# A change to a kernel

A Trainium2 kernel in raw Bass. Each change is traced through the code before it is run; then its result is given, and at the end why.

## The inputs

From the reference program:

~~~python
D_MODEL = 1024
BATCH = 1
SEQ = 512
DEPTH = 2
DEC_BATCH = 8
DEC_SEQ = 8
PAST_LEN = 1024
PAGE_SIZE = 128
N_A_LAYERS = DEPTH // 2
N_B_LAYERS = DEPTH - N_A_LAYERS
RET_HEADS = 4
RET_DK = D_MODEL // RET_HEADS
RET_DV = 2 * D_MODEL // RET_HEADS
RET_CHUNK = 128
NSA_HEADS = 16
NSA_GROUPS = 4
HEADS_PER_GROUP = NSA_HEADS // NSA_GROUPS
HEAD_DIM = D_MODEL // NSA_HEADS
CMP_BLOCK = 32
CMP_STRIDE = 16
CMP_HIDDEN = HEAD_DIM
SEL_BLOCK = 64
N_SELECT = 16
N_LOCAL = 2
WINDOW = 512
Q_BLOCK = 64
D_FF = 2816
ROPE_THETA = 10000.0
EPS = 1e-6
NEG = -1e30
BIG = 1e9
N_ROWS = 4
kernel_name = 'yoco_retnet_nsa_macaron_step'
~~~

The reference program's inputs, by name, type and shape:

~~~text
x_prompt: float32 [1, 512, 1024]
x_sample: float32 [8, 8, 1024]
state_ret: float32 [1, 8, 4, 256, 512]
cache_kv: float32 [80, 128, 4, 4, 64]
cache_win: float32 [8, 512, 2, 4, 64]
page_table: int32 [8, 8]
ffn_norm: float32 [2, 2, 1024]
ffn_w_in: float32 [2, 2, 1024, 5632]
ffn_w_out: float32 [2, 2, 2816, 1024]
ret_norm: float32 [1, 1024]
ret_w_in: float32 [1, 1024, 6144]
ret_w_out: float32 [1, 2048, 1024]
kv_norm: float32 [1024]
kv_w: float32 [1024, 1536]
k_norm: float32 [3, 64]
cmp_w1: float32 [2, 2048, 64]
cmp_b1: float32 [2, 64]
cmp_w2: float32 [2, 64, 64]
cmp_pe: float32 [2, 32, 64]
nsa_norm: float32 [1, 1024]
nsa_w_in: float32 [1, 1024, 1072]
q_norm: float32 [1, 64]
nsa_w_out: float32 [1, 1024, 1024]
~~~

## The kernel

This version passes the check below. Parts that the changes do not touch are left out, as marked.

~~~python
from contextlib import ExitStack
import numpy as np
import concourse.bass as bass
from concourse import mybir
ALU = mybir.AluOpType
ACT = mybir.ActivationFunctionType
AX_X = mybir.AxisListType.X
F32 = mybir.dt.float32
F32R = mybir.dt.float32r
I32 = mybir.dt.int32
ds = bass.ds
P = 128
D = 1024
KT = D // P
PT, SB, SQ = 512, 8, 8
ST = SB * SQ
NT = PT + ST
HALF = NT // 2
FF = 2816
FT = FF // P
FH = FT // 2
RH, DK, DV = 4, 256, 512
# ... lines 23 to 25 left out
PAST, PAGE, NPHYS = 1024, 128, 80
NPG = PAST // PAGE
SEL = 64
NSEL = PAST // SEL
NC_P, NC_S = 31, 63
WIN = 512
# ... lines 32 to 34 left out
UA = KT * P
UB = FH * P
FFN_UNITS, FFN_USES = 2 * (2 * FH + KT), 2 * (FH + KT // 2)
RU, RU0, RU1 = 16, 9, 8
STAGES = ["ffn0", "ret", "ffn1", "kv", "ffn2", "nsa", "ffn3"]
UNITS = {"ret": RH * RU, "kv": 12, "nsa": 18}
USES = {"ret": (RH * RU0, RH * RU1), "kv": (5, 4), "nsa": (8, 8)}
def running(count):
    at, out = 0, {}
# ... lines 44 to 47 left out
U0, _ = running(lambda s: UNITS.get(s, FFN_UNITS))
# ... lines 49 to 51 left out
class Chain:
    def __init__(self, eng, sem):
        self.eng, self.sem, self.base, self.n = eng, sem, 0, 0
    def step(self, ins):
        ins.then_inc(self.sem, 1)
        self.n += 1
    def wait(self):
        self.eng.wait_ge(self.sem, self.base + self.n)
    def link(self, ins):
        self.step(ins)
        self.wait()
# ... lines 63 to 69 left out
def trunk_program(nc, a, o):
    with ExitStack() as ctx:
        def sb(stack, name, shape, dt=F32):
            return stack.enter_context(nc.sbuf_tensor(name, shape, dt))
        def sem(name):
            return ctx.enter_context(nc.semaphore(name))
# ... lines 76 to 81 left out
        ones_v, rot, ident, same = (mats[:, i, :] for i in range(4))
# ... lines 83 to 85 left out
        xf = sb(ctx, "x_normed", [P, 2, NT])
# ... lines 87 to 89 left out
        pgt = sb(ctx, "page_table", [1, SB * NPG], I32)
        rb = sb(ctx, "stats_broadcast", [P, 2, 5, P])
# ... lines 92 to 109 left out
        with kvp:
            k_t = sb(kvp, "k_T", [P, 4, NT])
            v_tok = sb(kvp, "v_tok", [P, 5, 512])
# ... lines 113 to 118 left out
            with ExitStack() as s:
                xh_f, xl_f = sb(s, "xh_f", [P, KT, NT], F32R), sb(s, "xl_f", [P, KT, NT], F32R)
                hh, hl = sb(s, "hh", [P, FH, NT], F32R), sb(s, "hl", [P, FH, NT], F32R)
                sg = sb(s, "silu_gate", [P, NT])
                hf = sb(s, "h_full", [P, NT])
            with ExitStack() as s:
                kraw = sb(s, "kv_raw", [P, 8, NT])
                parts_k = sb(s, "head_parts_k", [P, 4, NT])
                pg0 = sb(s, "cmp_pages_0", [P, NPG, 512])
# ... lines 128 to 131 left out
                with ExitStack() as s2:
                    xh_k = sb(s2, "xh_k", [P, KT, NT], F32R)
                    xl_k = sb(s2, "xl_k", [P, KT, NT], F32R)
                pages_in = [pg0, sb(s, "cmp_pages_1", [P, NPG, 512])]
# ... lines 136 to 140 left out
            with ExitStack() as s:
# ... lines 142 to 144 left out
                kp = sb(s, "k_pages", [P, NPG, 2, PAGE])
                cmask = sb(s, "cmp_mask", [P, 2, 4, NC_P])
                smask = sb(s, "new_key_mask", [P, SB, 64])
                wmask = sb(s, "window_mask", [P, 8])
                iot = sb(s, "block_numbers", [P, 14])
                ovl = sb(s, "overlap", [NC_S, 14])
                vp = sb(s, "v_pages", [P, NPG, 256])
                with ExitStack() as s2:
                    xh_n = sb(s2, "xh_n", [P, KT, NT], F32R)
                    xl_n = sb(s2, "xl_n", [P, KT, NT], F32R)
                    parts_n = sb(s2, "head_parts_n", [P, 4, NT])
                    sel_e = sb(s2, "gate_rows", [ST, SB, P])
                    sel_m = sb(s2, "gate_mask", [P, 48])
                    gw = sb(s2, "gates_by_row", [P, SB, 48])
                ah, al = sb(s, "ah", [P, KT, NT], F32R), sb(s, "al", [P, KT, NT], F32R)
                with ExitStack() as s2:
                    cm_r = sb(s2, "unit_and_causal", [P, 2, P], F32R)
                    pr = sb(s2, "probs", [P, 2, 2, PT])
                    prt = sb(s2, "probs_T", [P, 2, 2, PT])
                    c64 = sb(s2, "cmp_stats", [P, 2, 64])
                    vcr = sb(s2, "vc_by_tile", [P, 256])
                    stat = sb(s2, "att_stats", [P, 2, 2, 2])
                    sums = sb(s2, "att_sums", [P, 4, 2])
                    ls = sb(s2, "att_gates", [P, 2, 2])
                with ExitStack() as s2:
                    kw = sb(s2, "k_window", [P, 2, WIN])
                    vw = sb(s2, "v_window", [P, 4, 256])
# ... lines 172 to 178 stand in the diff
                    sst2 = sb(s2, "sample_stats", [P, 16])
# ... lines 180 to 187 stand in the diff
                    for t in (oh_r, ol_r))
        pm, og = xf, sq[:, :, 0:DV]
        rb_flat = rb.rearrange("p a i d -> p (a i d)")
        ssb = rb_flat[:, 0:5 * P].rearrange("p (c i) -> p c i", c=5)
        qm = rb_flat[:, 5 * P:9 * P].rearrange("p (t b j i) -> p t b j i", t=2, b=2, j=4)
        def padded(t):
            first = rq[:, t, PT:PT + 1]
            return bass.AP(first.tensor, first.offset, [first.ap[0], [2 * SQ, 4], [1, 32]])
        rb_rows = rb.rearrange("p a i d -> p (a i) d")
        pct = [over_resting(atab, P, KT), over_resting(rb_rows, P, KT)]
        pc = prt.rearrange("p a g c -> p (a g c)")
        pc_valid = pc.rearrange("p (b c) -> p b c", c=32)[:, :, 0:NC_P]
        q_flat, v_flat = q.rearrange("p t c -> p (t c)"), v_tok.rearrange("p t c -> p (t c)")
        kps = [kp[:, :, :, :], q_flat[:, 0:NPG * 2 * PAGE].rearrange("p (j g c) -> p j g c", j=NPG, g=2)]
        kps_flat = [kp.rearrange("p j g c -> p j (g c)"),
                    q_flat[:, 0:NPG * 2 * PAGE].rearrange("p (j c) -> p j c", j=NPG)]
        vps = [vp[:, :, :], q_flat[:, 2048:2048 + NPG * 256].rearrange("p (j c) -> p j c", j=NPG)]
        kws = [kw[:, :, :], v_flat[:, 0:2 * WIN].rearrange("p (g c) -> p g c", g=2)]
        vws = [vw[:, :, :], v_flat[:, 1024:2048].rearrange("p (k c) -> p k c", k=4)]
        ps = ctx.enter_context(nc.psum_tensor("ps", [P, 8, 512], F32))
# ... lines 208 to 215 left out
        phase = sem("phase_done")
# ... lines 217 to 224 left out
        consts = [(gain, "gain"), (mats, "mats"), (mcol, "mcol"), (causal, "causal"), (pgt, "pt")]
# ... lines 226 to 228 left out
        def barrier(eng, n):
            eng.drain().then_inc(phase, 1)
            eng.wait_ge(phase, 4 * n)
        def split_high(act, u, slot, size, after=True):
# ... lines 233 to 235 left out
            act.activation(wh[:, slot, 0:size], wf[:, slot, 0:size], ACT.Copy).then_inc(hi_ready, 1)
# ... lines 237 to 240 left out
        def add_squares(dve, ready, n_ready, used, n_used, slot):
# ... lines 242 to 244 left out
            dve.tensor_tensor(r[:, :], r[:, :], sq[:, slot, :], ALU.add).then_inc(used, 1)
# ... lines 246 to 249 left out
        def square(act, m, k, slot, row):
# ... lines 251 to 253 left out
            act.activation(row, x[:, ds(k, 1), :].rearrange("p o c -> p (o c)"), ACT.Square).then_inc(sq_ready, 1)
        def add_square(dve, m, j, slot):
            q_ = roots_before(m)
            first = isinstance(j, int) and j == 1
# ... lines 258 to 263 left out
        def by_token_pe(pe, n, bank=7):
# ... lines 265 to 268 left out
        def by_token_act(act, n, bank=7):
            act.wait_ge(rt_sum, rt_before(n) + 1)
            act.activation(rt[:, 0:4], ps[:, bank, 0:4], ACT.Copy).then_inc(rt_ready, 1)
            act.activation(rt[0:ST, 4:5], ps[0:ST, bank, 4:5], ACT.Copy).then_inc(rt_ready, 1)
# ... lines 273 to 275 left out
        def high(act, xh, g0, k):
            act.activation(xh[:, k, :], x[:, k, :], ACT.Copy, scale=gain[:, g0 + k:g0 + k + 1]).then_inc(xh_ready, 1)
        def norm_act(act, n, m, xh, g0):
# ... lines 279 to 286 left out
            else:
                s = STAGES[m]
                act.wait_ge(w_used, U0[s])
# ... lines 290 to 363 left out
        def ffn_pe(pe, f, s, n, m):
            for h in range(2):
# ... lines 366 to 378 left out
                pe.wait_ge(h_ready, FH * (2 * f + h + 1))
                take_block(pe, ub + 22, 0, f0 + FH)
                for k in range(FH):
                    if k == FH - 1:
                        pe.wait_ge(h_ready, 1 + FH * (2 * f + h + 1))
# ... lines 384 to 388 left out
        def ffn_act(act, ca, f, s, n, m, last):
            stored(act, f)
            norm_act(act, n, m, xh_f, G_FFN + 8 * f)
            for h in range(2):
# ... lines 393 to 399 left out
                def outs(i, more=True):
# ... lines 401 to 404 left out
                    if end:
                        for k in range(1 if last_i else 2):
                            act.wait_ge(free[k], (F0, F1)[k][s] + 15 * h + FH + i + 1)
                            first = isinstance(i, int) and i == k == 0
# ... lines 409 to 419 left out
        def ffn_dve(dve, cv, f, s, n, m, last):
            stored(dve, f)
            norm_dve(dve, cv, n, m, xh_f, xl_f, G_FFN + 8 * f)
            for h in range(2):
                ub, f0, f1 = U0[s] + 30 * h, F0[s] + 15 * h, F1[s] + 15 * h
                def pair(j, size):
                    u = ub + 2 * j
                    dve.wait_ge(w_used, u + 1)
                    if not (isinstance(j, int) and f == h == j == 0):
                        dve.wait_ge(h_ready, 1 + FH * (2 * f + h) + j)
# ... lines 430 to 432 left out
                    dve.wait_ge(sg_ready, FH * (2 * f + h) + j + 1)
# ... lines 434 to 437 left out
                    dve.tensor_tensor(hl[:, ds(j, 1), :], hf[:, :].unsqueeze(1),
                                      hh[:, ds(j, 1), :].bitcast(F32), ALU.subtract).then_inc(h_ready, 1)
# ... lines 440 to 481 left out
        def past(eng, s, n):
            if n > 0:
                eng.wait_ge(s, n)
# ... lines 485 to 488 left out
        def head_pe(pe, h):
            u0, a0, a1 = head_at(h)
            more = h + 1 < RH
# ... lines 492 to 512 left out
            def scores(c):
                b = S_BANK[c]
                c0, m = TILES[c]
                for t in range(2):
                    asks = rq[:, t, c0:c0 + m] if c < 4 else padded(t)
                    pe.matmul(ps[0:m, b, 0:P], rk[:, t, c0:c0 + m], asks, start=(t == 0), stop=(t == 1))
                for t in range(2):
                    mm = pe.transpose(ps[0:m, b, P + P * t:2 * P + P * t], rk[:, t, c0:c0 + m], ident)
                mm.then_inc(s_done, 1)
# ... lines 522 to 618 left out
        def ret_act(act, ca):
            norm_act(act, N_RET, 1, xh_r, G_RET)
            def taken(u, slot, to):
                act.wait_ge(w_used, u + 1)
                act.activation(wide(to), bank2(2 * slot), ACT.Copy).then_inc(free[slot], 1)
# ... lines 624 to 628 left out
        def head_act(act, h, taken):
            u0, a0, a1 = head_at(h)
            more = h + 1 < RH
# ... lines 632 to 638 left out
            act.activation(rv[0:ST, 4, :], ps[0:ST, 0, :], ACT.Copy, scale=rt[0:ST, 4:5]).then_inc(free[0], 1)
            for t in range(4):
                act.activation(rv[:, t, :], ps[:, 4 + t, :], ACT.Copy, scale=rt[:, t:t + 1]).then_inc(v_ready, 1)
            act.wait_ge(v_ready, 4 * h + 4)
            act.activation(rvh[:, :, :], rv[:, 0:4, :], ACT.Copy).then_inc(vh_ready, 1)
# ... lines 644 to 647 left out
            def copied(n, slot):
# ... lines 649 to 651 left out
                act.activation(on[:, slot, :], ps[:, 7, :], ACT.Copy).then_inc(o_copied, 1)
# ... lines 653 to 656 left out
            def high(c):
                act.wait_ge(og_mid, 5 * h + c + 1)
                c0, m = TILES[c]
                act.activation(oh_r[:, :, c0:c0 + m], og[:, c % 2, 0:4 * m].rearrange("p (v m) -> p v m", v=4),
                               ACT.Copy).then_inc(og_high, 1)
# ... lines 662 to 694 left out
        def head_dve(dve, cv, h):
            u0, a0, a1 = head_at(h)
            more = h + 1 < RH
# ... lines 698 to 702 left out
            def scores(n):
                c = ORDER[n]
                b = S_BANK[c]
                dve.wait_ge(s_done, 5 * h + n + 1)
                m = TILES[c][1]
                dec = rdec if c < 4 else rsdec
                cv.step(dve.tensor_tensor(ssb[0:m, c, :], ps[0:m, b, 0:P], dec[:, h, :], ALU.mult))
                keys = ps[0:m, b, P:3 * P]
                if c == 4:
                    for n in range(4):
                        ins = dve.tensor_scalar(km[:, n, :], keys, rcol[0:m, 1 + n, h:h + 1], None, ALU.mult)
                        if n < 3:
                            cv.step(ins)
                    ins.then_inc(sk_ready, 1)
                else:
                    cv.link(dve.tensor_scalar(kth[:, c, :], keys, rcol[:, 0, h:h + 1], None, ALU.mult))
                    dve.scalar_tensor_tensor(ktl[:, c, :], keys, rcol[:, 0, h:h + 1],
                                             kth[:, c, :].bitcast(F32), ALU.mult, ALU.subtract
                                             ).then_inc(sk_ready, 1)
            def carried(c):
# ... lines 723 to 727 left out
                else:
                    dve.wait_ge(o_done, 6 * h + 2 + c)
                    dve.scalar_tensor_tensor(state[:, :, :], state[:, :, :], rcol[:, 5, h:h + 1], two,
                                             ALU.mult, ALU.add).then_inc(st_done, 1)
# ... lines 732 to 765 left out
            def updated(odd, t, bank):
                dve.wait_ge(up_done, 4 * h + 2 * odd + t + 1)
                dve.scalar_tensor_tensor(sst[:, :, t, :], sst[:, :, t, :], rcol[:, 6, h:h + 1],
                                         ps[:, bank:bank + 4, :], ALU.mult, ALU.add).then_inc(up_new, 1)
# ... lines 770 to 811 left out
            dve.tensor_tensor(on[:, 2, :], on[:, 2, :], ps[:, 7, :], ALU.add).then_inc(o_added, 1)
# ... lines 813 to 820 left out
            for i in range(4):
                u = u0 + 10 + 2 * more + i
                for k in range(2):
# ... lines 824 to 830 left out
                    dve.tensor_tensor(t, t, bank2(2 * k), ALU.add).then_inc(free[k], 1)
# ... lines 832 to 903 left out
        def item_sums_pe(pe, j, bank, form=BY_TOKEN):
# ... lines 905 to 910 left out
        def item_spread_pe(pe, j, b0, b1, form=BY_TOKEN):
            pe.wait_ge(hq_wide, j + 1)
            past(pe, hq_out, j)
            for t, (c0, m) in enumerate(form[0]):
                out = ps[:, b0, c0:c0 + m] if c0 < 512 else ps[:, b1, 0:m]
                mm = pe.matmul(out, rb[0:m, j % 2, t, :], ident[0:m, 0:m], start=True, stop=True)
# ... lines 917 to 922 left out
        def item_square_act(act, j, raw, n=NT):
            past(act, hq_sum, j - 1)
            act.activation(sq[:, j % 2, 0:n], raw, ACT.Square).then_inc(hq_sq, 1)
        def item_root_act(act, j, bank, form=BY_TOKEN):
# ... lines 927 to 932 left out
        def item_widen_dve(dve, cv, j):
            dve.wait_ge(hq_root, 2 * j + 2)
            past(dve, hq_spread, j - 1)
            cv.link(dve.reciprocal(st[:, j % 2, :, :], st[:, j % 2, :, :]))
            dve.tensor_copy(rb[:, j % 2, :, :].rearrange("p i (w d) -> p i w d", w=2),
                            st[:, j % 2, :, :].unsqueeze(3).to_broadcast([P, 5, 2, DH])).then_inc(hq_wide, 1)
        def item_normed_dve(dve, cv, j, b0, b1, raw, col, part, form=BY_TOKEN):
            dve.wait_ge(hq_spread, j + 1)
            past(dve, hq_rot, j - 1)
# ... lines 942 to 945 left out
            past(dve, hq_out, j)
        def item_cos_dve(dve, cv, j, part):
            cv.step(dve.tensor_tensor(part[:, 2, :], part[:, j % 2, :], atab[:, 0, :], ALU.mult))
        def item_out_dve(dve, cv, j, b0, b1, part, out):
            dve.wait_ge(hq_rot, j + 1)
            past(dve, hq_out, j)
            for b, cols, at in BY_TOKEN[2]:
                cv.step(dve.tensor_tensor(part[:, 3, cols], ps[:, (b0, b1)[b], at], atab[:, 1, cols], ALU.mult))
            cv.wait()
            dve.tensor_tensor(out, part[:, 2, :], part[:, 3, :], ALU.add).then_inc(hq_out, 1)
            dve.wait_ge(hq_out, j + 1)
        def past_cos_dve(dve, cv, j, part, nc_, n):
# ... lines 958 to 960 left out
            cv.step(dve.tensor_tensor(rows(part[:, 2, 0:n]), rows(part[:, j % 2, 0:n]), table, ALU.mult))
        def past_out_dve(dve, cv, j, bank, part, nc_, n, out):
# ... lines 963 to 965 left out
            past(dve, hq_out, j)
            table = ctab[:, 1, 0:nc_].unsqueeze(1).to_broadcast([P, n // nc_, nc_])
            cv.step(dve.tensor_tensor(rows(part[:, 3, 0:n]), rows(ps[:, bank, 0:n]), table, ALU.mult))
            cv.wait()
            dve.tensor_tensor(out, part[:, 2, 0:n], part[:, 3, 0:n], ALU.add).then_inc(hq_out, 1)
# ... lines 971 to 976 stand in the diff
            sem(n) for n in ("cmp_product", "cmp_next_ready", "cmp_hidden_ready", "cmp_gelu_ready",
                             "kc_product", "vc_product", "kc_raw_ready", "vc_taken"))
        UK, N_KV = U0["kv"], 3
        KV_BARRIER, ATT_BARRIER = 1, 2
# ... lines 981 to 985 left out
        def chunks_of(e):
            return (NC_P, 32) if batch_of(e) is None else (NC_S, 64)
        def kv_pe(pe):
            first_pair_pe(pe, UK, (F0["kv"], F1["kv"]), xh_k, xl_k, 3)
            item_sums_pe(pe, 0, 6)
            for i in range(2, 8):
# ... lines 992 to 995 left out
                unit_pe(pe, UK + i, i % 2, (F0, F1)[i % 2]["kv"] + i // 2, KT, xh_k, xl_k, between)
# ... lines 997 to 1006 left out
                elif i == 5:
                    pe.wait_ge(kv_tabs, 16 * 5)
            pe.wait_ge(free[0], F0["kv"] + 4)
# ... lines 1010 to 1021 left out
                                           start=(k == 0 and n == 0), stop=(k == KT - 1 and n == 2))
                mm.then_inc(w_used, 1)
            barrier(pe, KV_BARRIER)
            def hidden(e):
                b = batch_of(e)
# ... lines 1027 to 1033 stand in the diff
                        if b is None:
                            rhs, ch = xp[:, v, :, t, :], 32
                        else:
                            rhs, ch = pages_in[b % 2][:, :, v * 256:(v + 1) * 256].rearrange(
                                "p j (g t c) -> p t g j c", g=G, t=8)[:, t], 64
                        mm = pe.matmul(ps[:, SLOTS[e % 2][v], 0:G * ch], w1[:, v, t, :], rhs,
                                       start=(t == 0), stop=(t == 7))
                    mm.then_inc(cp_h, 1)
            def out(e):
                nc_, _ = chunks_of(e)
                pe.wait_ge(cp_ge, 2 * e + 2)
                past(pe, ck_ready, e)
                past(pe, vc_taken, e)
# ... lines 1047 to 1073 left out
        def kv_act(act, ca):
            norm_act(act, N_KV, 3, xh_k, G_KV)
            for i in range(8):
                split_high(act, UK + i + 2, i % 2, UA)
                if i < 4:
                    act.wait_ge(free[i % 2], (F0, F1)[i % 2]["kv"] + 1 + i // 2)
# ... lines 1080 to 1083 left out
            act.activation(cb[:, :, 0], ps[DH:P, 4, 1:4:2], ACT.Copy).then_inc(pos_ready, 1)
# ... lines 1085 to 1088 left out
            act.activation(v_tok[0:ST, 4, :], ps[0:ST, 0, :], ACT.Copy, scale=rt[0:ST, 4:5]).then_inc(free[0], 1)
# ... lines 1090 to 1092 left out
            barrier(act, KV_BARRIER)
            def taken(e):
                row = 0 if batch_of(e) is None else batch_of(e) + 1
                n = 2 * chunks_of(e)[0]
                act.wait_ge(cp_kc, e + 1)
                act.activation(ck[:, row, 0:n], ps[:, 2, 0:n], ACT.Copy).then_inc(ck_ready, 1)
            for e in range(N_CMP):
                nc_, ch = chunks_of(e)
                for v in range(2):
                    act.wait_ge(cp_h, 2 * e + v + 1)
# ... lines 1103 to 1121 left out
        def kv_dve(dve, cv):
# ... lines 1123 to 1138 left out
            dve.tensor_tensor(cb[:, :, 1], cb[:, :, 1], gain[0:DH, G_B1:G_B1 + 2], ALU.add
# ... lines 1140 to 1142 left out
            barrier(dve, KV_BARRIER)
            for par in range(2):
                for g in range(2):
                    for v in range(2):
                        src = kraw[g * DH:(g + 1) * DH, 2 * v:2 * v + 2, 0:PT].rearrange(
# ... lines 1148 to 1151 left out
            def taken(e):
                b, (nc_, _) = batch_of(e), chunks_of(e)
                out_v = vc_p[:, :] if b is None else vc_s[:, b, :]
# ... lines 1155 to 1162 left out
            for e in range(N_CMP):
                nc_, ch = chunks_of(e)
                for v in range(2):
                    dve.wait_ge(cp_p1, 2 * e + v + 1)
                    dve.tensor_tensor(
# ... lines 1168 to 1170 left out
                        ALU.add).then_inc(cp_hid, 1)
# ... lines 1172 to 1184 left out
        def kv_pool(pool, cg):
            pool.wait_ge(free[0], F0["kv"])
            pool.wait_ge(free[1], F1["kv"])
            for t, name in ((atab, "atab"), (ctab, "ctab")):
                pool.dma_start(t[:], a[name]).then_inc(kv_tabs, 16)
            for t, name in ((w1, "w1"), (w2, "w2"), (pe_t, "pe")):
                pool.dma_start(t[:], a[name]).then_inc(kv_tabs, 16)
            def batch(b, s, products=None):
# ... lines 1193 to 1199 stand in the diff
            batch(0, 0)
            pool.wait_ge(free[0], F0["kv"] + 4)
            pool.wait_ge(free[1], F1["kv"] + 4)
            pool.dma_start(o["kv_fm"][:, 0:4, :], kraw[:, 0:4, :]).then_inc(kv_sent, 16)
            barrier(pool, KV_BARRIER)
            pool.dma_start(o["kv_fm"][:, 4:8, :], k_t[:, :, :]).then_inc(kv_sent, 16)
            pool.dma_start(o["kv_tok"][:, 0:4, :], v_tok[:, 0:4, :]).then_inc(kv_sent, 16)
            pool.dma_start(o["kv_tok"][0:ST, 4, :], v_tok[0:ST, 4, :]).then_inc(kv_sent, 16)
            batch(1, 1)
# ... lines 1209 to 1214 stand in the diff
        gate_ready, gsel_done, gs_ready = sem("gates_ready"), sem("gate_rows_done"), sem("sample_gates_ready")
        gs_mid, gate_tabs = sem("gates_masked"), sem("gate_tables_in")
        def q_pe(pe):
            first_pair_pe(pe, UN, (F0["nsa"], F1["nsa"]), xh_n, xl_n, 5)
            item_sums_pe(pe, I_Q, 6)
# ... lines 1220 to 1249 left out
            for b in range(SB):
                mm = pe.matmul(ps[:, 2, 48 * b:48 * b + 48], sel_e[:, b, :], gt[0:ST, 4, :],
# ... lines 1252 to 1309 left out
        def past(eng, s, n):
            if n > 0:
                eng.wait_ge(s, n)
        def half(g):
            return slice(DH * g, DH * (g + 1))
        def att_pe(pe):
            def scores(n):
                t, i, j = part(n)
                past(pe, a_exp, n - 1)
                if n == 0:
                    pe.wait_ge(m_ready, 2)
                w = P * (i + 1)
                k = t // 4 + 2 * j
                for g in range(2):
                    pe.matmul(ps[:, 2 * j + g, 0:w], q[half(g), t, i * P:(i + 1) * P], k_t[half(g), k, 0:w],
                              start=True, stop=False, skip_group_check=True)
                for g in range(2):
                    mm = pe.matmul(ps[:, 2 * j + g, i * P:w], cm_r[:, 0, :], cm_r[:, 1, :], start=False,
                                   stop=True, skip_group_check=True)
                mm.then_inc(a_s, 1)
# ... lines 1330 to 1338 left out
            def values(n):
                t, i, j = part(n)
                pe.wait_ge(a_ptv, n + 1)
                pe.wait_ge(a_pta, n + 1)
                if i == j == 0:
                    past(pe, a_o, t - 1)
                def to(g):
                    return ps[half(g), 6 + t % 2, i * P:(i + 1) * P]
                def group(g):
                    return (2 * (t // 4) + g) * DH
                if j == 0:
                    rows = slice(32 * i, 32 * i + 32)
                    for g in range(2):
                        pe.matmul(to(g), vcr[rows, group(g):group(g) + DH], pct[g][rows, t, :], start=True,
                                  stop=False, skip_group_check=True)
                for k in range(i + 1):
                    for g in range(2):
                        c0 = 256 * j + group(g)
                        mm = pe.matmul(to(g), v_tok[:, k, c0:c0 + DH], prt[:, n % 2, g, k * P:(k + 1) * P],
                                       start=False, stop=(j == 1 and k == i), skip_group_check=True)
                mm.then_inc(a_v, 1)
# ... lines 1360 to 1384 left out
        def att_act(act, ca):
            def probs(n):
# ... lines 1387 to 1401 left out
            def high(t):
                act.wait_ge(a_v, 8 * t + 8)
                act.activation(ah[:, t, 0:PT], ps[:, 6 + t % 2, :], ACT.Copy).then_inc(a_high, 1)
            act.activation(cm_r[:, 0, :], ident, ACT.Copy).then_inc(m_ready, 1)
            act.activation(cm_r[:, 1, :], causal[:, :], ACT.Copy).then_inc(m_ready, 1)
            act.wait_ge(c_x, 1)
            act.activation(pc_valid, pc_valid, ACT.Exp, scale=SCALE).then_inc(c_e, 1)
# ... lines 1409 to 1420 left out
        def att_dve(dve, cv):
# ... lines 1422 to 1426 left out
            def scaled(n):
# ... lines 1428 to 1432 left out
                for g in range(2):
                    row = pr[:, j, g, 0:P * (i + 1)]
# ... lines 1435 to 1482 left out
        def att_pool(pool, cg):
# ... lines 1484 to 1486 left out
            for i in range(4):
                ins = pool.tensor_copy(vcr[32 * i:32 * i + NC_P, :], vc_p[:, :])
                if i < 3:
                    cg.link(ins)
# ... lines 1491 to 1497 left out
        N_IN = 16 * (NPG + 1)
        smp_tabs, win_sent, qa_ready, qb_ready = (sem(n) for n in (
            "sample_tables_in", "window_sent", "block_diagonal_ready", "batch_q_ready"))
        (pc_s, pc_x, pc_e, pc_p, pc_t, c_ti, c_tp, c_imp, c_v, c_o) = (sem(f"past_cmp_{n}") for n in (
            "scores", "shifted", "exp", "probs", "turned", "importance_taken", "probs_taken", "importance",
            "values", "o_ready"))
        (b_s, b_mx, b_exp, b_t1, b_t1v, b_t1a, b_v1, b_t2, b_t2v, b_t2a, b_v2, b_o, b_ot) = (
            sem(f"sample_{n}") for n in (
                "scores", "max", "exp", "turned1", "taken1_v", "taken1_a", "values1", "turned2", "taken2_v",
                "taken2_a", "values2", "o_ready", "o_turned"))
        def smp_pe(pe):
# ... lines 1509 to 1520 left out
            for b in range(SB):
                mm = pe.transpose(ps[0:NC_S, 2 + b // 4, b % 4 * P:(b % 4 + 1) * P], pcs[:, b, :], ident)
# ... lines 1523 to 1528 left out
            for b in range(SB):
                for g in range(G):
                    mm = pe.matmul(ps[32 * g:32 * g + 32, 0, b * DH:(b + 1) * DH], prob_t[:, b, 32 * g:32 * g + 32],
                                   vc_s[:, b, g * DH:(g + 1) * DH], start=True, stop=True, tile_position=(0, 32 * g))
            mm.then_inc(c_v, 1)
            pe.wait_ge(c_o, 1)
            def scores(b, s, turn):
                pe.wait_ge(qb_ready, b + 1)
                pe.wait_ge(kin[s], N_IN * (turn + 1))
                pe.nop(nofuse=True)
                for h in range(2):
                    for g in range(2):
                        pe.matmul(ps[64 * g:64 * g + 64, h, :], qb[:, s, g, :], kps[s][:, 4 * h:4 * h + 4, g, :],
                                  start=True, stop=True)
                for g in range(2):
# ... lines 1544 to 1553 stand in the diff
                    mm = pe.matmul(ps[32 * g:32 * g + 32, 5, n * DH:(n + 1) * DH], probs[:, 32 * g:32 * g + 32],
                                   keys[:, g * DH:(g + 1) * DH], start=first, stop=last, skip_group_check=True,
                                   tile_position=(0, 32 * g))
# ... lines 1557 to 1589 stand in the diff
                    batch(2 * bp + s, s, bp)
            batch(SB - 2, 0, SB // 2 - 1)
            batch(SB - 1, 1, SB // 2 - 1, False)
            pe.wait_ge(b_o, 1 + SB)
            for b in range(SB):
                mm = pe.transpose(ps[0:DH, b // 4, b % 4 * P:(b % 4 + 1) * P], oa[:, b, :], ident)
            mm.then_inc(b_ot, 1)
        def smp_act(act):
            act.wait_ge(pc_x, 1)
            act.activation(pcs[:, :, :], pcs[:, :, :], ACT.Exp, scale=SCALE).then_inc(pc_e, 1)
# ... lines 1600 to 1620 stand in the diff
            dve.wait_ge(smp_tabs, 16 * 4)
            def over(t, n):
                return t.unsqueeze(2).to_broadcast([P, SB, n])
            dve.wait_ge(pc_s, 1)
            first = ps[:, 5, 0:SB * NC_S].rearrange("p (b c) -> p b c", b=SB)
            cv.link(dve.tensor_reduce(cst[:, 0, :], first, AX_X, ALU.max))
            dve.tensor_tensor(pcs[:, :, :], first, over(cst[:, 0, :], NC_S), ALU.subtract).then_inc(pc_x, 1)
            dve.wait_ge(pc_e, 1)
            cv.link(dve.tensor_reduce(cst[:, 1, :], pcs[:, :, :], AX_X, ALU.add))
# ... lines 1630 to 1639 left out
            cv.link(dve.tensor_reduce(cst[:, 1, :], dtmp[:, 1], AX_X, ALU.max))
            cv.link(dve.tensor_tensor(dtmp[:, 0], numbers, over(cst[:, 1, :], 14), ALU.is_equal))
            cv.link(dve.tensor_scalar(drop[:, :, 1:15], dtmp[:, 0], NEG, None, ALU.mult))
            dve.wait_ge(c_v, 1)
            cv.link(dve.tensor_tensor(oa[:, :, :], ps[:, 0, :].rearrange("p (b c) -> p b c", b=SB), over(gs[:, :, 0], DH),
# ... lines 1645 to 1651 stand in the diff
                past = slc[:, 0:PAST].rearrange("p (s t) -> p s t", s=NSEL)
# ... lines 1653 to 1660 stand in the diff
            def batch(b, more=True):
# ... lines 1662 to 1676 stand in the diff
                dve.scalar_tensor_tensor(to, ps[:, 5, DH:2 * DH], sst2[:, 15:16], to, ALU.mult, ALU.add
                                         ).then_inc(b_o, 1)
            maxima(0)
            cv.loop(SB - 1, 2 + 6 + 1, batch)
            batch(SB - 1, False)
            dve.wait_ge(b_ot, 1)
            for g in range(2):
                cv.step(dve.tensor_copy(
# ... lines 1685 to 1687 left out
            cv.link(dve.tensor_copy(ah[:, :, PT:NT], os_))
            cv.step(dve.tensor_tensor(al[:, :, PT:NT], os_, ah[:, :, PT:NT].bitcast(F32), ALU.subtract))
        def diagonal_pool(pool, cg):
            cg.link(pool.memset(qbd, 0.0))
            for g in range(2):
                rows = slice(g * DH, (g + 1) * DH)
                for t in range(2):
                    ins = pool.tensor_copy(
                        qbd[rows, :, t, 32 * g:32 * g + 32].rearrange("p b (h q) -> p h b q", h=HG),
                        q[rows, t * HG:(t + 1) * HG, PT:NT].rearrange("p h (b q) -> p h b q", b=SB))
                    ins.then_inc(qa_ready, 1)
                pool.wait_ge(qa_ready, 2 * g + 2)
        def values_pool(pool, b, s):
            for j in range(NPG):
# ... lines 1702 to 1711 stand in the diff
            values_pool(pool, 1, 1)
            pool.dma_start(vws[1], a["win_v"][1]).then_inc(vin[1], 16)
            def batch(b, s):
                pool.wait_ge(b_s, 1 + b + 1)
                pool.nop(nofuse=True)
                diagonal(b + 2, s)
                pool.wait_ge(b_v1, b + 1)
                pool.nop(nofuse=True)
                values_pool(pool, b + 2, s)
                pool.wait_ge(b_v2, 1 + b + 1)
                pool.nop(nofuse=True)
                pool.dma_start(vws[s], a["win_v"][ds(b + 2, 1)].rearrange("o p g c -> p (o g) c")
                               ).then_inc(vin[s], 16)
            with pool.Fori(0, SB // 2 - 1) as bp:
                for s in range(2):
                    batch(2 * bp + s, s)
        def smp_sp(sp):
            def pages(b, s):
                for j in range(NPG):
                    page = sp.value_load(pgt[0:1, ds(b * NPG + j, 1)], min_val=0, max_val=NPHYS - 1)
                    sp.dma_start(kps_flat[s][:, j], a["pages_k"][ds(page, 1)].rearrange("o p c -> p (o c)")
                                 ).then_inc(kin[s], 16)
            sp.wait_ge(phase, 4 * ATT_BARRIER)
            pages(0, 0)
            sp.wait_ge(phase, 4 * (ATT_BARRIER + 1))
            for s in range(2):
                if s:
                    pages(1, 1)
                sp.dma_start(kws[s], a["win_k"][s]).then_inc(kin[s], 16)
            with sp.Fori(1, SB // 2) as bp:
                for s in range(2):
                    sp.wait_ge(b_s, 2 * bp + s)
                    sp.nop(nofuse=True)
                    pages(2 * bp + s, s)
                    sp.dma_start(kws[s], a["win_k"][ds(2 * bp + s, 1)].rearrange("o p g c -> p (o g) c")
# ... lines 1747 to 1770 left out
        def nsa_dve(dve, cv):
# ... lines 1772 to 1778 left out
            for i in range(8):
# ... lines 1780 to 1783 left out
                dve.tensor_tensor(t, t, bank2(2 * (i % 2)), ALU.add).then_inc(free[i % 2], 1)
                if i < 7:
                    split_low(dve, UN + 12 + i, i % 2, UA)
        def nsa_pool(pool, cg):
# ... lines 1788 to 1790 left out
            pool.dma_start(sel_m[:], a["sel_m"]).then_inc(gate_tabs, 16)
            pool.dma_start(cmask[:], a["cmask"]).then_inc(att_in, 16)
            for t, name in ((smask, "smask"), (wmask, "wmask"), (iot, "iot"), (ovl, "ovl")):
                pool.dma_start(t[:], a[name]).then_inc(smp_tabs, 16)
            barrier(pool, ATT_BARRIER)
# ... lines 1796 to 1802 stand in the diff
        @block.sync
        def _(sp):
            for i in range(KT // 2):
                sp.dma_start(x[:, 2 * i:2 * i + 2, :], a["x"][:, 2 * i:2 * i + 2, :]).then_inc(x_in[i], 16)
            def load(u, slot, src, size):
                if not (isinstance(u, int) and u < 2):
                    sp.wait_ge(lo_ready, u - 1)
                sp.dma_start(wf[:, slot, 0:size], src).then_inc(landed[slot], 16)
            def load_run(u0, first, count, src, size):
                def two(i, j):
                    for k in range(2):
                        load(u0 + 2 * i + k, k, src[ds(first + 2 * i + k, 1)].rearrange("o p c -> p (o c)"),
                             size)
                start = 0
                if u0 == 0:
                    two(0, 0)
                    start = 1
                with sp.Fori(start, count // 2) as i:
                    two(i, 0)
            ia = ib = 0
# ... lines 1823 to 1831 stand in the diff
                    load_run(U0[s] + 14, ia + 14, 4, a["wa"], UA)
                    ia += UNITS[s]
                else:
                    load_run(U0[s], ia, UNITS[s], a["wa"], UA)
                    ia += UNITS[s]
            for i in range(KT // 2):
                for k in range(2):
                    sp.wait_ge(free[k], (F0_END, F1_END)[k] - KT // 2 + 1 + i)
                    sp.dma_start(o["y"][:, 2 * i + k, :], x[:, 2 * i + k, :]).then_inc(out_done, 16)
            sp.wait_ge(out_done, 16 * KT)
        @block.tensor
        def _(pe):
            pe.wait_ge(consts_in, 16 * N_CONST)
            for s in STAGES:
# ... lines 1846 to 1849 left out
                if s == "kv":
# ... lines 1851 to 1854 left out
        def _(act):
# ... lines 1856 to 1858 left out
            for s in STAGES:
# ... lines 1860 to 1863 left out
                if s == "kv":
# ... lines 1865 to 1868 left out
        def _(dve):
# ... lines 1870 to 1875 left out
            for s in STAGES:
# ... lines 1877 to 1880 left out
                if s == "kv":
# ... lines 1882 to 1885 left out
        def _(pool):
            cg = Chain(pool, chain_g)
            for t, name in consts:
                pool.dma_start(t[:], a[name]).then_inc(consts_in, 16)
            for counted in (h_ready, b_s, b_o, b_v2, b_t2, b_t2v, b_t2a):
                pool.nop(nofuse=True).then_inc(counted, 1)
# ... lines 1892 to 1902 left out
def constants():
# ... lines 1904 to 1911 left out
    row = np.arange(P)
    same = ((row[:, None] // 32 == row[None] // 32) & (row[:, None] % SQ == row[None] % SQ)).astype(f)
# ... lines 1914 to 1935 left out
    at, real = row % 32 % SQ, row % 32 < 2 * SQ
    batch = 2 * (row // 32) + row % 32 // SQ
# ... lines 1938 to 1976 left out
def layouts(v):
# ... lines 1978 to 2000 left out
    kv = [blocks(np.concatenate([kw[:, i] for i in (2, 4, 0, 1)], 1)),
# ... lines 2002 to 2008 left out
    two = [np.concatenate([n, n])[:, None] for n in (*v["k_norm"], v["q_norm"][0])]
# ... lines 2010 to 2043 left out
def assemble(res):
# ... lines 2045 to 2048 left out
    win = np.stack([fm[:, 3], tok[:, 1]], 1)
# ... lines 2050 to 2056 left out
~~~

## The check

Each version is built for the chip and then run in the instruction-level simulator with its race detector on. The run must end, and the outputs must be finite and agree with the reference within bounds. A version can fail by a data race, a semaphore race, a deadlock, NaN or inf, wrong values, a read of memory that it has not written, or a refusal by the build. The simulator fills memory that was never written with NaN and refuses most reads of bytes that still belong to an earlier tile.

## Change 1, to the kernel above

~~~diff
--- before.py
+++ after.py
@@ -172,7 +172,7 @@
                     ps_ = sb(s2, "sample_probs", [P, 1088 + 576])
                     qb = sb(s2, "q_of_batch", [P, 2, 2, 64])
                     pcs = sb(s2, "past_probs_cmp", [P, SB, NC_S])
-                    new_t = sb(s2, "new_probs_T", [ST, 2, P])
+                    new_v = sb(s2, "new_values", [P, 2, 256])
                     drop = sb(s2, "dropped_block", [P, SB, NSEL])
                     dtmp = sb(s2, "block_choice", [P, 2, SB, 14])
                     cst = sb(s2, "past_cmp_stats", [P, 3, SB])
@@ -180,8 +180,9 @@
                     oa = sb(s2, "sample_o", [P, SB, DH])
         def over_resting(t, rows, k):
             return t.rearrange("p a c -> p (a c)")[0:rows, 0:k * P].rearrange("p (k c) -> p k c", k=k)
+        pst_w = over_resting(xf, P, 4)
         imp_t, prob_t = over_resting(xf, NC_S, SB), over_resting(sq, NC_S, SB)
-        pst = over_resting(rb.rearrange("p a i d -> p (a i) d"), P, 8)
+        pst = over_resting(rb.rearrange("p a i d -> p (a i) d"), P, 9)
         qbd = over_resting(atab, P, SB).rearrange("p b (t r) -> p b t r", t=2)
         os_ = r[:, 0:KT * ST].rearrange("p (t c) -> p t c", t=KT)
         rvh, rvl = (t.rearrange("p a c -> p (a c)")[:, 0:NCH * DV].rearrange("p (k c) -> p k c", k=NCH)
@@ -971,6 +972,7 @@
             dve.wait_ge(hq_out, j + 1)
         kv_tabs, kvv_ready, kv_sent = sem("kv_tables_in"), sem("kv_v_ready"), sem("kv_rows_sent")
         pin = [sem("cmp_pages_in_0"), sem("cmp_pages_in_1")]
+        pin_sp = [sem("cmp_pages_in_0_sp"), sem("cmp_pages_in_1_sp")]
         pos_ready = sem("cmp_position_part")
         bias_done, bias_ready, xp_ready = sem("cmp_bias_product"), sem("cmp_bias_ready"), sem("cmp_prompt_ready")
         cp_h, cp_p1, cp_hid, cp_ge, cp_kc, cp_vc, ck_ready, vc_taken = (
@@ -1027,7 +1029,10 @@
                 if b is None:
                     pe.wait_ge(xp_ready, 8)
                 else:
-                    pe.wait_ge(pin[b % 2], 16 * NPG * (b // 2 + 1))
+                    half = 8 * NPG
+                    pe.wait_ge(pin[b % 2], half * (b // 2 + 1) + (0 if b % 2 else half))
+                    if b:
+                        past(pe, pin_sp[b % 2], half * (b // 2 + b % 2))
                 past(pe, cp_hid, 2 * (e - 1))
                 for v in range(2):
                     for t in range(8):
@@ -1193,7 +1198,7 @@
                 if products is not None:
                     pool.wait_ge(cp_h, products)
                     pool.nop(nofuse=True)
-                for j in range(NPG):
+                for j in range(NPG if products is None and s == 0 else NPG // 2):
                     page = pool.value_load(pgt[0:1, ds(b * NPG + j, 1)], min_val=0, max_val=NPHYS - 1)
                     pool.dma_start(pages_in[s][:, j, :], a["pages_cmp"][ds(page, 1)].rearrange("o p c -> p (o c)")
                                    ).then_inc(pin[s], 16)
@@ -1209,6 +1214,22 @@
             batch(2, 0, 2)
             batch(3, 1, 6)
             with pool.Fori(2, SB // 2) as bp:
+                for s in range(2):
+                    batch(2 * bp + s, s, 4 * bp + 2 * s)
+        def kv_sp(sp):
+            def batch(b, s, products=None):
+                if products is not None:
+                    sp.wait_ge(cp_h, products)
+                    sp.nop(nofuse=True)
+                for j in range(NPG // 2, NPG):
+                    page = sp.value_load(pgt[0:1, ds(b * NPG + j, 1)], min_val=0, max_val=NPHYS - 1)
+                    sp.dma_start(pages_in[s][:, j, :], a["pages_cmp"][ds(page, 1)].rearrange("o p c -> p (o c)")
+                                 ).then_inc(pin_sp[s], 16)
+            sp.wait_ge(phase, 4 * KV_BARRIER)
+            batch(1, 1)
+            batch(2, 0, 2)
+            batch(3, 1, 6)
+            with sp.Fori(2, SB // 2) as bp:
                 for s in range(2):
                     batch(2 * bp + s, s, 4 * bp + 2 * s)
         UN, N_Q, I_Q = U0["nsa"], 4, 7
@@ -1544,10 +1565,10 @@
                     pe.matmul(ps[64 * g:64 * g + 64, 2, 0:ST], qb[:, s, g, :], k_t[:, g, PT:NT],
                               start=True, stop=True)
                 for g in range(2):
-                    pe.matmul(ps[64 * g:64 * g + 64, 3, :], qb[:, s, g, :], kws[s][:, g, :], start=True, stop=True)
+                    pe.matmul(ps[64 * g:64 * g + 64, 2, 448:512], qb[:, s, g, :], k_t[:, 2 + g, PT:NT],
+                              start=True, stop=True)
                 for g in range(2):
-                    mm = pe.matmul(ps[64 * g:64 * g + 64, 4, 0:ST], qb[:, s, g, :], k_t[:, 2 + g, PT:NT],
-                                   start=True, stop=True)
+                    mm = pe.matmul(ps[64 * g:64 * g + 64, 3, :], qb[:, s, g, :], kws[s][:, g, :], start=True, stop=True)
                 mm.then_inc(b_s, 1)
             def values(n, probs, keys, first, last):
                 for g in range(G):
@@ -1557,33 +1578,32 @@
                 return mm
             def batch(b, s, turn, more=True):
                 pe.wait_ge(b_exp, b + 1)
-                pe.wait_ge(b_t2v, 1 + 2 * b)
+                if more:
+                    scores(b + 1, 1 - s, turn + s)
                 pe.wait_ge(b_t2a, 1 + b)
                 for k in range(8):
                     mm = pe.transpose(ps[:, 6 + k // 4, k % 4 * P:(k % 4 + 1) * P], ps_[:, k * P:(k + 1) * P],
                                       ident)
                 mm.then_inc(b_t1, 1)
-                if more:
-                    scores(b + 1, 1 - s, turn + s)
+                pe.wait_ge(b_o, 1 + b)
+                pe.transpose(ps[:, 5, P:2 * P], ps_[:, 8 * P:9 * P], ident)
+                pe.wait_ge(b_t2v, 1 + b)
+                for k in range(4):
+                    mm = pe.transpose(ps[:, 4, k * P:(k + 1) * P], ps_[:, (9 + k) * P:(10 + k) * P], ident)
+                mm.then_inc(b_t2, 1)
                 pe.wait_ge(vin[s], N_IN * (turn + 1))
-                pe.wait_ge(b_t1v, b + 1)
                 pe.wait_ge(b_t1a, b + 1)
-                pe.wait_ge(b_o, 1 + b)
+                pe.wait_ge(b_t2a, 1 + b + 1)
                 pe.nop(nofuse=True)
                 for k in range(8):
                     mm = values(0, pst[:, k, :], vps[s][:, k, :], k == 0, False)
                 mm.then_inc(b_v1, 1)
+                values(0, pst[:, 8, :], new_v[:, 0, :], False, True)
+                pe.wait_ge(b_t2v, 1 + b + 1)
+                pe.nop(nofuse=True)
                 for k in range(4):
-                    pe.transpose(ps[:, 6, k * P:(k + 1) * P], ps_[:, 1088 + k * P:1088 + (k + 1) * P], ident)
-                pe.transpose(ps[0:ST, 7, 0:P], ps_[:, 1024:1088], ident)
-                pe.transpose(ps[0:ST, 7, P:2 * P], ps_[:, 1600:1664], ident).then_inc(b_t2, 1)
-                pe.wait_ge(b_t2v, 1 + 2 * b + 2)
-                pe.wait_ge(b_t2a, 1 + b + 1)
-                pe.nop(nofuse=True)
-                values(0, new_t[:, 0, :], v_tok[0:ST, 4, 0:256], False, True)
-                for k in range(4):
-                    values(1, pst[:, k, :], vws[s][:, k, :], k == 0, False)
-                values(1, new_t[:, 1, :], v_tok[0:ST, 4, 256:512], False, True).then_inc(b_v2, 1)
+                    values(1, pst_w[:, k, :], vws[s][:, k, :], k == 0, False)
+                values(1, pst[:, 8, :], new_v[:, 1, :], False, True).then_inc(b_v2, 1)
             scores(0, 0, 0)
             with pe.Fori(0, SB // 2 - 1) as bp:
                 for s in range(2):
@@ -1600,21 +1620,24 @@
             act.wait_ge(pc_t, 2)
             act.activation(prob_t, ps[0:NC_S, 2:4, :].rearrange("p k (b r) -> p (k b) r", b=4), ACT.Copy
                            ).then_inc(c_tp, 1)
-            def batch(b):
+            def exps(b):
                 act.wait_ge(b_mx, b + 1)
-                act.wait_ge(b_t2, 1 + b)
                 act.activation(ps_[:, 0:1088], ps[:, 0:3, :].rearrange("p b c -> p (b c)")[:, 0:1088], ACT.Exp,
                                bias=sst2[:, 6:7], scale=SCALE, accum_out=sst2[:, 8:9])
-                act.activation(ps_[:, 1088:1664], ps[:, 3:5, :].rearrange("p b c -> p (b c)")[:, 0:576], ACT.Exp,
+                act.activation(ps_[:, 1088:1664], ps[:, 2:4, :].rearrange("p b c -> p (b c)")[:, 448:1024], ACT.Exp,
                                bias=sst2[:, 7:8], scale=SCALE, accum_out=sst2[:, 9:10]).then_inc(b_exp, 1)
+            def copies(b):
                 act.wait_ge(b_t1, b + 1)
-                act.activation(pst[:, 4:8, :], ps[:, 7, :].rearrange("p (k c) -> p k c", k=4), ACT.Copy
+                act.wait_ge(b_v2, 1 + b)
+                act.activation(pst[:, 0:8, :], ps[:, 6:8, :].rearrange("p b (k c) -> p (b k) c", k=4), ACT.Copy
                                ).then_inc(b_t1a, 1)
                 act.wait_ge(b_t2, 1 + b + 1)
-                act.activation(new_t[:, :, :], ps[0:ST, 7, 0:2 * P].rearrange("p (k c) -> p k c", k=2), ACT.Copy
-                               ).then_inc(b_t2a, 1)
-            with act.Fori(0, SB) as b:
-                batch(b)
+                act.activation(pst[:, 8, :], ps[:, 5, P:2 * P], ACT.Copy).then_inc(b_t2a, 1)
+            exps(0)
+            with act.Fori(0, SB - 1) as b:
+                copies(b)
+                exps(b + 1)
+            copies(SB - 1)
         def smp_dve(dve, cv):
             dve.memset(drop[:, :, :], 0.0).then_inc(drop_set, 1)
             dve.wait_ge(drop_set, 1)
@@ -1645,7 +1668,7 @@
                                       ALU.mult))
             dve.drain().then_inc(c_o, 1)
             slc = ps[:, 0:3, :].rearrange("p b c -> p (b c)")
-            win = ps[:, 3:5, :].rearrange("p b c -> p (b c)")
+            win = ps[:, 2:4, :].rearrange("p b c -> p (b c)")[:, 448:1024]
             def maxima(b):
                 dve.wait_ge(b_s, 1 + b + 1)
                 new = flat(smask[:, ds(b, 1), :])
@@ -1653,8 +1676,8 @@
                 cv.step(dve.tensor_tensor(
                     past, past, flat(drop[:, ds(b, 1), :]).unsqueeze(2).to_broadcast([P, NSEL, SEL]), ALU.add))
                 cv.step(dve.tensor_tensor(slc[:, 1024:1088], slc[:, 1024:1088], new, ALU.add))
-                cv.step(dve.tensor_tensor(win[:, 512:576], win[:, 512:576], new, ALU.add))
-                cv.link(dve.tensor_tensor(win[:, 0:SQ], win[:, 0:SQ], wmask[:, :], ALU.add))
+                cv.step(dve.tensor_tensor(win[:, 0:64], win[:, 0:64], new, ALU.add))
+                cv.link(dve.tensor_tensor(win[:, 64:64 + SQ], win[:, 64:64 + SQ], wmask[:, :], ALU.add))
                 cv.step(dve.tensor_reduce(sst2[:, 5:6], win[:, 0:576], AX_X, ALU.max))
                 cv.link(dve.tensor_reduce(sst2[:, 4:5], slc[:, 0:1088], AX_X, ALU.max))
                 dve.tensor_scalar(sst2[:, 6:8], sst2[:, 4:6], -SCALE, None, ALU.mult).then_inc(b_mx, 1)
@@ -1662,15 +1685,10 @@
                 dve.wait_ge(b_exp, b + 1)
                 cv.link(dve.reciprocal(sst2[:, 12:14], sst2[:, 8:10]))
                 cv.link(dve.tensor_tensor(sst2[:, 14:16], sst2[:, 12:14], flat(gs[:, ds(b, 1), 1:3]), ALU.mult))
-                dve.wait_ge(b_t1, b + 1)
-                dve.tensor_copy(pst[:, 0:4, :], ps[:, 6, :].rearrange("p (k c) -> p k c", k=4)).then_inc(b_t1v, 1)
                 if more:
                     maxima(b + 1)
                 dve.wait_ge(b_t2, 1 + b + 1)
-                for k in range(2):
-                    dve.tensor_copy(pst[:, 2 * k:2 * k + 2, :],
-                                    ps[:, 6, 256 * k:256 * k + 256].rearrange("p (k c) -> p k c", k=2)
-                                    ).then_inc(b_t2v, 1)
+                dve.tensor_copy(pst_w, ps[:, 4, :].rearrange("p (k c) -> p k c", k=4)).then_inc(b_t2v, 1)
                 dve.wait_ge(b_v2, 1 + b + 1)
                 to = flat(oa[:, ds(b, 1), :])
                 cv.link(dve.scalar_tensor_tensor(to, ps[:, 5, 0:DH], sst2[:, 14:15], to, ALU.mult, ALU.add))
@@ -1702,10 +1720,13 @@
                 page = pool.value_load(pgt[0:1, ds(b * NPG + j, 1)], min_val=0, max_val=NPHYS - 1)
                 pool.dma_start(vps[s][:, j, :], a["pages_v"][ds(page, 1)].rearrange("o p c -> p (o c)")
                                ).then_inc(vin[s], 16)
-        def smp_pool(pool):
+        def smp_pool(pool, cg):
             def diagonal(b, s):
                 pool.tensor_copy(qb[:, s, :, :].rearrange("p t r -> p (t r)"),
                                  qbd[:, ds(b, 1)].rearrange("p o t r -> p (o t r)")).then_inc(qb_ready, 1)
+            cg.link(pool.memset(new_v[:, :, :], 0.0))
+            cg.link(pool.tensor_copy(new_v[0:ST, 0, :], v_tok[0:ST, 4, 0:256]))
+            cg.link(pool.tensor_copy(new_v[ST:P, 1, :], v_tok[0:ST, 4, 256:512]))
             diagonal(0, 0)
             diagonal(1, 1)
             pool.dma_start(vws[0], a["win_v"][0]).then_inc(vin[0], 16)
@@ -1796,7 +1817,7 @@
             att_pool(pool, cg)
             diagonal_pool(pool, cg)
             barrier(pool, ATT_BARRIER + 1)
-            smp_pool(pool)
+            smp_pool(pool, cg)
             barrier(pool, ATT_BARRIER + 2)
         ROOTS = {"ffn0": 0, "ret": 1, "ffn1": 2, "kv": 3, "ffn2": None, "nsa": 4, "ffn3": 5}
         NORMS = {s: i for i, s in enumerate(STAGES)}
@@ -1823,9 +1844,14 @@
             for s in STAGES:
                 if s.startswith("ffn"):
                     for h in range(2):
-                        load_run(U0[s] + 30 * h, ia, 2 * FH, a["wa"], UA)
+                        ahead = 2 if s == "ffn2" and h == 0 else 0
+                        load_run(U0[s] + 30 * h + ahead, ia + ahead, 2 * FH - ahead, a["wa"], UA)
                         load_run(U0[s] + 30 * h + 2 * FH, ib, KT, a["wb"], UB)
                         ia, ib = ia + 2 * FH, ib + KT
+                elif s == "kv":
+                    load_run(U0[s], ia, UNITS[s] + 2, a["wa"], UA)
+                    kv_sp(sp)
+                    ia += UNITS[s]
                 elif s == "nsa":
                     load_run(U0[s], ia, 14, a["wa"], UA)
                     smp_sp(sp)
~~~

### Trace

1. Hunks in order.
- Allocation: `new_t` [ST,2,P] (1024 B) becomes `new_v` [P,2,256] (2048 B).
- Views: `pst_w` is added over `xf` (512 of 1152 columns), and `pst` over `rb` grows to 9 rows.
- Compression: `pin_sp` is added, half the pages move to SP, `hidden` gets new waits, and `kv_sp` is new.
- `smp_pe`: new window scores go to bank 2 columns 448:512, window scores to bank 3. Window probabilities are turned in bank 4 and new-key ones in bank 5 columns 128:256. `scores(b + 1)` moves earlier.
- `smp_act`: split into `exps` and `copies`. `smp_dve`: `win` is re-based, copies are removed, and `pst_w` is copied.
- `smp_pool`: fills `new_v`.
- SP stage loop: loads 14 units in kv and 20 in the first half of ffn2.

2. Page counts. `half = 64`.
- Batch 0 is loaded by Pool alone, 8 pages. `pin[0]` reaches 128, and the wait is 64*1+64 = 128.
- Batch 1: `pin[1]` is 64 and `pin_sp[1]` is 64*(0+1) = 64; four pages on each queue.
- Batch 2: `pin[0]` is 128+64 = 192 and the wait is 64*2+64 = 192. `pin_sp[0]` waits for 64.
- Batch 3: 128 and 128. Batch 6: `pin[0]` is 128+3*64 = 320 and the wait is 64*4+64 = 320; `pin_sp[0]` is 192 against 64*3.
- Batch 7: 256 and 64*(3+1) = 256.

All agree.

3. Can a count be met by the wrong DMAs? Batch 2 goes out after `cp_h` reaches 2 and batch 3 after 6. For bp=2, batches 4 and 5 go out after 8 and 10. The evaluation order implied is b0, prompt, b1, b2, b3, so each gate is the last product of the slot's former user. PE waited for that user's page semaphores before that product, so two batches never share a semaphore in flight. The full multiple of 16 means landed data, as the Trainium skill's DMA page states. Closed.

4. Is SP allowed to write `pages_in[1]`, which lies where `xh_k` ended? `sp.wait_ge(phase, 4 * KV_BARRIER)` needs four drained engines. It also orders the `pgt` load before SP's `value_load`, since PE waited on `consts_in`. `phase` cannot exceed 4 by an early fifth increment, because each engine waits for 4 before its next barrier. Closed.

5. Does SP now starve kv or ffn2?
- kv loads 12 units plus 2. Those two are units `U0["ffn2"]` and +1, read from `ia+12` and `ia+13`. `ia` then rises by 12, and ffn2 begins at `ia + 2` with 22-2 = 20 units (10 pairs), then `ia += 22`. No unit is skipped or repeated.
- The extra loads wait for kv units 10 and 11 to be split. Those lines are left out, but the `v_tok` products that use the units must precede the barrier, since `v_tok` is stored straight after it. The earlier version let SP run on to the same loads with the same waits.
- `kv_sp` waits only on `phase` and on `cp_h`, and `cp_h` for batch b needs pages whose gate lies two uses back. There is no cycle.

6. Score layout. `slc` is banks 0, 1 and bank 2 columns 0:64. `win` is flat 448:1024 of banks 2 and 3: 64 new keys, then 512 window keys. The mask goes to `win[:, 0:64]` and `wmask` to `win[:, 64:72]`, which is the window's first 8. ACT reads the same slice into `ps_[1088:1664]`, so 1024:1088 is new selected, 1088:1152 new window, 1152:1664 window. Does the second `start=True` in bank 2 spoil the first result? The PSUM page says `first_mm` clears bits, not data, and both groups are single matmuls. Closed.

7. Values. Block 8 (1024:1152) turned has new selected keys on rows 0:64 and new window keys on rows 64:128. `new_v[:,0]` is nonzero on rows 0:64 and `new_v[:,1]` on rows 64:128, with zeros elsewhere, so both products are the former ones. Window blocks (9+k)*128 run 1152 to 1664, exact. `v_tok` chunk 4 starts at column 2048, past `kws[1]` and `vws[1]`, so it is still intact.

8. Who writes `new_v` before PE reads? Pool does a memset and two copies, each with `cg.link`, which also covers the GpSimd cross-core hazard of overlapping writes. Only then does `diagonal(0, 0)` raise `qb_ready`, and `scores(0)` waits for it. The writes follow ATT_BARRIER+1, so the reused space is free. The 0-to-64 partition shift has the form of the `vcr` copies.

9. Bank 5. Batch b waits `b_o` ≥ 1+b: 1 at b=0 from the initial increment, 8 at b=7, so DVE has finished batch b-1. The transpose fills columns 128:256, and ACT reads them after `b_t2`. PE starts `values` only after `b_t2a` ≥ b+2, so no same-bank overlap and no open group is cleared. Group 0 ends at block 8 with stop before group 1 starts. Closed.

10. Bank 4. The transposes wait `b_t2v` ≥ 1+b, the DVE copy of b-1. DVE reads after `b_t2`, while PE works in bank 5. Before `pst_w` is read PE waits for b+2; DVE increments once per batch, from initial 1. For b=0, b=3, b=7 the waits are 2, 5, 9, and the semaphore reaches 2, 5, 9.

11. Banks 6 and 7. PE waits `b_t2a` ≥ 1+b, whose increment follows ACT's big copy of b-1, which PE also waited for by `b_t1a`. Banks 0 to 3: `scores(b + 1)` follows `b_exp` ≥ b+1, after both exps and the DVE maxima.

12. SBUF reuse. `ps_` is rewritten by `exps(b + 1)` after `copies(b)` waited for `b_t1` and `b_t2`. `pst` 0:8 is rewritten after `b_v2` ≥ 1+b, hence the products of b-1. `pst_w` is rewritten by DVE, which waited on `b_v2` in the batch before. `imp_t` shares `xf`, but DVE used the importance result before the loop. `sst2[8:10]` is rewritten only after `b_mx`, which follows DVE's reciprocal.

13. Removed waits. `b_t1v` is neither raised nor awaited now; its copies went to ACT under `b_t1a`. The DVE chain count is still 2 + 6 + 1: two links, six in `maxima`, one in the output.

14. Deadlock trial at b=0: exps(0), scores(1) (`qb_ready` 2 comes from `diagonal(1, 1)`, `kin[1]` from the first loads), transposes, ACT copies with `b_v2` = 1, `b_t2`. DVE `maxima(1)` needs `b_s` 3, raised by scores(1) before; then come the copy, values, `b_v2` = 2, `b_o` = 2. Middle batches repeat this: Pool's `diagonal(b + 2)` needs `b_s` ≥ b+2, already raised. At b=7 ACT runs `copies(SB - 1)` and PE passes `more=False`. Closed.

15. Operands: the ACT copy of banks 6:8 merges (b k) at stride 128, fp32. `pst` uses 1152 of 1280 columns. The SBUF growth is 1 KiB, and the total cannot be formed from the printed lines.

16. No fault was found. The riskiest new access is the transpose into bank 5 beside the value sums, closed by `pe.wait_ge(b_t2a, 1 + b + 1)` and `pe.wait_ge(b_o, 1 + b)`. What remains open is space and the omitted kv lines. The forecast is a pass.

Verdict before the run: it passes the check (chance of passing: 85 in 100).

### Result

The version passed the check.

## Why change 1 passed

A near version failed with a data race:

~~~text
PsumBankConflict: PSUM bank conflict (core 0): PE WRITE(ps) and the earlier PE WRITE(ps) both use PSUM bank 5, partitions 0-31, and nothing orders them: the earlier instruction is PE instruction #15337 and engine PE is only synchronized with PE instructions through #15304. PSUM collision: two Tensor Engine matmuls from different row tiles (stationary operands at SBUF partitions 0 and 64, tiling mode 64x32) write the same PSUM bank quadrant (partitions 0-31 and 0-31) without ordering. The PE array runs different row tiles of one tiling mode concurrently; on trn2 this is NRT error 1004 (PSUM_COLLISION) at 4 or more fp32 columns per matmul and silently wrong sums at 1-2 columns.
[cut]
~~~

From that version to this one (the hunks that bear on the fault; 2 others are left out):

~~~diff
--- before.py
+++ after.py
@@ -173,4 +173,5 @@
                     qb = sb(s2, "q_of_batch", [P, 2, 2, 64])
                     pcs = sb(s2, "past_probs_cmp", [P, SB, NC_S])
+                    new_v = sb(s2, "new_values", [P, 2, 256])
                     drop = sb(s2, "dropped_block", [P, SB, NSEL])
                     dtmp = sb(s2, "block_choice", [P, 2, SB, 14])
@@ -1570,9 +1571,9 @@
                     mm = pe.matmul(ps[64 * g:64 * g + 64, 3, :], qb[:, s, g, :], kws[s][:, g, :], start=True, stop=True)
                 mm.then_inc(b_s, 1)
-            def values(n, probs, keys, first, last, row=0):
+            def values(n, probs, keys, first, last):
                 for g in range(G):
                     mm = pe.matmul(ps[32 * g:32 * g + 32, 5, n * DH:(n + 1) * DH], probs[:, 32 * g:32 * g + 32],
                                    keys[:, g * DH:(g + 1) * DH], start=first, stop=last, skip_group_check=True,
-                                   tile_position=(row, 32 * g))
+                                   tile_position=(0, 32 * g))
                 return mm
             def batch(b, s, turn, more=True):
@@ -1598,10 +1599,10 @@
                     mm = values(0, pst[:, k, :], vps[s][:, k, :], k == 0, False)
                 mm.then_inc(b_v1, 1)
-                values(0, pst[0:ST, 8, :], v_tok[0:ST, 4, 0:256], False, True)
+                values(0, pst[:, 8, :], new_v[:, 0, :], False, True)
                 pe.wait_ge(b_t2v, 1 + b + 1)
                 pe.nop(nofuse=True)
                 for k in range(4):
                     values(1, pst_w[:, k, :], vws[s][:, k, :], k == 0, False)
-                values(1, pst[ST:P, 8, :], v_tok[ST:P, 4, 256:512], False, True, ST).then_inc(b_v2, 1)
+                values(1, pst[:, 8, :], new_v[:, 1, :], False, True).then_inc(b_v2, 1)
             scores(0, 0, 0)
             with pe.Fori(0, SB // 2 - 1) as bp:
@@ -1721,8 +1721,11 @@
                 pool.dma_start(vps[s][:, j, :], a["pages_v"][ds(page, 1)].rearrange("o p c -> p (o c)")
                                ).then_inc(vin[s], 16)
-        def smp_pool(pool):
+        def smp_pool(pool, cg):
             def diagonal(b, s):
                 pool.tensor_copy(qb[:, s, :, :].rearrange("p t r -> p (t r)"),
                                  qbd[:, ds(b, 1)].rearrange("p o t r -> p (o t r)")).then_inc(qb_ready, 1)
+            cg.link(pool.memset(new_v[:, :, :], 0.0))
+            cg.link(pool.tensor_copy(new_v[0:ST, 0, :], v_tok[0:ST, 4, 0:256]))
+            cg.link(pool.tensor_copy(new_v[ST:P, 1, :], v_tok[0:ST, 4, 256:512]))
             diagonal(0, 0)
             diagonal(1, 1)
~~~

The place most easily broken is bank 5, where every value product of a batch lands in `ps[32 * g:32 * g + 32, 5, n * DH:(n + 1) * DH]`. The window's new-key probabilities stand on rows 64 to 127 of turned block 8. The near version contracted just those rows: `values(1, pst[ST:P, 8, :], v_tok[ST:P, 4, 256:512], False, True, ST)` at row tile 64, and `values(0, pst[0:ST, 8, :], ...)` at row tile 0.

The message names two TensorE writes, stationary operands at partitions 0 and 64, mode 64x32, both in bank 5, partitions 0-31. The pair is likely those two calls at g=0. The four full-height window blocks between them did not order them for the checker. The rule is in the message and on the skill's PSUM page: different row tiles of one tiling mode must not write one bank quadrant unordered.

This version passes all 128 rows, `values(0, pst[:, 8, :], new_v[:, 0, :], False, True)` and the same for `new_v[:, 1, :]`, with `tile_position=(0, 32 * g)`, so all the value products share one row tile. The unwanted half is cancelled by zeros: `cg.link(pool.memset(new_v[:, :, :], 0.0))`, then the copies to rows 0:64 and 64:128, all before `diagonal(0, 0)` raises `qb_ready`.

On a chip. No chip run of this version is shown, and a pass in the simulator leaves that open.

The trace in hindsight. The forecast was right. Steps 7 and 8 decided it: the zero-padded `new_v` gives the former products, and it is filled before PE's first `scores`. Recounted, the page waits (128, 64, 192, 320, 256), the `b_t2v` waits 2, 5, 9, and the chain count 2 + 6 + 1 hold. 

The gap is in steps 7, 9 and 16: the last two treat bank 5 as waits and open groups, and none of the three asks which row tiles write it, though that is what the padding and the fixed row 0 secure. Step 5 rested on left-out kv lines, step 3 on an implied order of batches, and step 15 left the space total open. The passing run settles those three for the checker.

To carry over. When a change alters which partitions a matmul contracts, list the row tile and tiling mode of every TensorE write into the same PSUM bank and quadrant. If zero padding keeps them on one row tile, check that the zeros are written before the first product.
